# A change to a kernel

A Trainium2 kernel in raw Bass. Each change is traced through the code before it is run; then its result is given, and at the end why.

## The inputs

From the reference program:

~~~python
D_MODEL = 1024
BATCH = 1
SEQ = 256
DEPTH = 2
GRID_W = 64
CTX_LEN = 256
HEAD_DIM = 64
N_Q_HEADS = 8
N_KV_HEADS = 2
Q_PER_KV = N_Q_HEADS // N_KV_HEADS
ATTN_WIDTH = N_Q_HEADS * HEAD_DIM
KV_WIDTH = N_KV_HEADS * HEAD_DIM
N_FOURIER_GROUPS = 8
FOURIER_GROUP_DIM = 64
FOURIER_WIDTH = N_FOURIER_GROUPS * FOURIER_GROUP_DIM
MIX_WIDTH = ATTN_WIDTH + FOURIER_WIDTH
IN_WIDTH = ATTN_WIDTH + 2 * KV_WIDTH + FOURIER_WIDTH
WINDOW = 128
BLOCK = 128
FFN_HIDDEN = -(-8 * D_MODEL // (3 * 256)) * 256
ROPE_THETA = 10000.0
ROPE_PAIRS_PER_AXIS = HEAD_DIM // 4
RMS_EPS = 1e-6
N_MOD = 6
NEG_INF = -1e30
CHUNK = 64
D_RWKV = D_MODEL // 2
RWKV_HEAD = 64
RWKV_HEADS = D_RWKV // RWKV_HEAD
LORA_W = 64
LORA_A = 64
LORA_V = 32
LORA_G = 160
RWKV_GN_EPS = 64e-5
D_MLSTM = D_MODEL // 2
MLSTM_HEADS = 4
MLSTM_HEAD = D_MLSTM // MLSTM_HEADS
CONV_W = 4
MLSTM_NORM_EPS = 1e-5
D_FF = ((8 * D_MODEL // 3 + 255) // 256) * 256
NORM_EPS = 1e-6
HALF = 0.5
N_GATE = 2 * D_MODEL
def setup_inputs(seed=0):
    out = dict(first_inputs(seed))
    for name, value in second_inputs(seed + 1).items():
        if name != "x":
            out[name + "_2"] = value
    return out
def setup_inputs(seed=0):
    import zlib
    import numpy as np
    out = dict(_drawn_inputs(seed))
    spreads = {}
    factors = {'sink': 8.0,
     'rw_w_up_2': 4.106,
     'rw_a0_2': 3.311,
     'rw_k_k_2': 4.796,
     'rw_k_a_2': 2.863,
     'rw_gn_w_2': 3.502,
     'rw_gn_b_2': 7.171,
     'vres_bias_2': 62.32,
     'ml_conv_b_2': 8.0,
     'ml_i_bias_2': 64.0,
     'ml_norm_w_2': 3.248,
     'vres_down_2': 8.0,
     'vres_up_2': 8.0,
     'ffn2_norm_2': 3.263}
    for name, (base, spread) in spreads.items():
        noise = np.random.default_rng([zlib.crc32(name.encode()), seed]).standard_normal(out[name].shape)
        drawn = base * np.exp(spread * noise) if base else spread * noise
        out[name] = __import__('jax').numpy.asarray(drawn.astype(out[name].dtype))
    for name, factor in factors.items():
        out[name] = (out[name] * factor).astype(out[name].dtype)
    return out
~~~

## The kernel

This version passes the check below. Parts that the changes do not touch are left out, as marked.

~~~python
from contextlib import ExitStack
import numpy as np
import concourse.bass as bass
from concourse import mybir
F32 = mybir.dt.float32
F32R = mybir.dt.float32r
ALU = mybir.AluOpType
ACT = mybir.ActivationFunctionType
AX_X = mybir.AxisListType.X
P = 128
D = 1024
T = 256
KD = D // P
# ... lines 14 to 17 left out
HD = 64
# ... lines 19 to 22 left out
RMS_EPS, GN_EPS, ML_EPS = 1e-6, 64e-5, 1e-5
# ... lines 24 to 29 left out
ADA_FIRST = KD
ADA_EARLY = ADA_FIRST - 2
# ... lines 32 to 52 left out
C2, C2_N = spans([("ident", P), ("ones", P), ("headones", P), ("headsum", QT * 8), ("headrow", QT * P),
                  ("restart", T), ("strict", CHUNK), ("incl", CHUNK), ("low1", CHUNK), ("up1", CHUNK),
                  ("eye", CHUNK)] + [(f"lev{m}", CHUNK) for m in LEVELS]
                 + [("tri", T + P), ("seli", 4), ("self", 4),
                    ("eps_rms", 1), ("eps_gn", 1), ("eps_ml", 1), ("one", 1)])
V, V_N = spans([("c", 2 * KD), ("b_ada", LAYERS * NMOD)]
               + [(f"{n}{l}", KD) for n in ("pre_mix", "post_mix", "pre_ffn", "post_ffn", "ffn1", "mix", "ffn2",
# ... lines 60 to 67 left out
def constants():
# ... lines 69 to 82 left out
    norm = 1.0 / np.sqrt(T * HD)
    two = np.kron(np.eye(2), np.ones((HD, HD)))
    chc, chs = (np.kron(np.eye(2), f(ch) * norm) for f in (np.cos, np.sin))
# ... lines 86 to 109 left out
    c2 = dict(ident=np.eye(P), ones=np.ones((P, P)), headones=two, headsum=headsum.reshape(P, -1),
              headrow=headrow.reshape(P, -1),
              restart=np.broadcast_to((pos % CHUNK != 0).astype(np.float32), (P, T)),
              strict=tall(s < t), incl=tall(s <= t), low1=tall((s == t + 1) & (t % 2 == 0)), up1=block(1),
              eye=tall(s == t), tri=tri, seli=seli,
              eps_rms=np.full((P, 1), RMS_EPS), eps_gn=np.full((P, 1), GN_EPS), eps_ml=np.full((P, 1), ML_EPS),
              one=np.ones((P, 1)), **{f"lev{m}": block(m) for m in LEVELS}, **{"self": self_})
    side = lambda part, where: np.concatenate([part[n] for n in where], 1).astype(np.float32)
    return side(c1, C1), side(c2, C2)
class Steps:
    def __init__(self, names):
        self.place = {n: i + 1 for i, n in enumerate(names)}
        self.count = len(names)
    def at(self, name, rnd):
        return rnd * self.count + self.place[name]
def program(nc, wa, wd, c1_in, c2_in, vec_in, small_in, four_in, x_in, ctx_in, out):
    with ExitStack() as ctx:
        def sb(name, *shape, dtype=F32):
            return ctx.enter_context(nc.sbuf_tensor(name, [P, *shape], dtype))
        def sem(name):
            return ctx.enter_context(nc.semaphore(name))
        ring_a = sb("ring_a", 2, 2, KD, P)
# ... lines 132 to 139 stand in the diff
        c2 = sb("c2", C2_N)
        vec = sb("vec", V_N)
        mod = sb("mod", LAYERS * NMOD, 2)
        gain = sb("gain", LAYERS, 4, KD, 2)
        cs = sb("cs", KD, 2)
        omka = sb("omka", LAYERS * QT)
        ada_rows = sb("ada_rows", 2, 2 * P)
        vfirst = sb("vfirst", QT, T)
        h_hi, h_lo = (sb(n, KD, T, dtype=F32R) for n in ("h_hi", "h_lo"))
        t_hi, t_lo = (sb(n, 2, KD, P, dtype=F32R) for n in ("t_hi", "t_lo"))
        with nc.sbuf_tensor("work", [P, WORK], F32) as work:
            pass
        w_hi, w_lo = (sb(n, 2, 2, KD, P, dtype=F32R) for n in ("w_hi", "w_lo"))
        d_hi, d_lo = (sb(n, 2, KD, P, dtype=F32R) for n in ("d_hi", "d_lo"))
# ... lines 154 to 159 stand in the diff
            return vec[:, V[name][0] + k:V[name][0] + k + 1]
        top = [0]
        def place(*shape):
            n = int(np.prod(shape))
            v = work[:, top[0]:top[0] + n]
            top[0] += n
            assert top[0] <= WORK, top[0]
            if len(shape) == 1:
                return v
            if len(shape) == 2:
                return v.rearrange("p (a b) -> p a b", b=shape[1])
            return v.rearrange("p (a b c) -> p a b c", b=shape[1], c=shape[2])
        def units(v):
            return v.rearrange("p j (c t) -> p (j c) t", t=CHUNK)
        h2 = place(KD, 2 * T)
        mixin = h2
        rtmp = place(5, T)
        qr = place(QT, T)
        kall = place(2 * T)
        v_tok = place(4, P)
# ... lines 180 to 188 left out
        hn = work[:, top[0] - KD * T:top[0]].rearrange("p (a b) -> p a b", b=T)
# ... lines 190 to 208 left out
        gate_a, gate_b = nsq, z[:, MQ:MQ + KD, 1:T + 1]
# ... lines 210 to 216 left out
        xs, xt = tmp, khc
        rr, nu, yy, yq = ws, aoff, at_, xs
        small_y = place(8, UNITS)
        am, ee, pm = (v.rearrange("p a b -> p (a b)")[:, 0:2 * (T + P)].rearrange("p (a b) -> p a b", b=T + P)
                      for v in (bh, kh, ws))
        dn, ems = aoff[:, 0:2, :], aoff[:, 2:4, :]
        hN = aa
        hc = mv.rearrange("p a b -> p (a b)").rearrange("p (a b) -> p a b", b=T)
        rows4 = work[0:4, rows_at:rows_at + 3 * T].rearrange("p (a b) -> p a b", b=T)
        row_m, row_f, row_g = (rows4[:, i, :] for i in range(3))
        ya, yb = gg, bhc
        inv_norm = tmp[0:8, 3, :]
        umix = work[:, 6 * QT * T:8 * QT * T].rearrange("p (a b) -> p a b", b=T)
        a_loaded = [sem("a_loaded0"), sem("a_loaded1")]
        d_loaded = [sem("d_loaded0"), sem("d_loaded1")]
        a_used, d_used = sem("a_used"), sem("d_used")
        early_loaded = [sem(f"early_loaded{i}") for i in range(ADA_EARLY)]
        in_loaded, vec_loaded, c2_loaded, const_loaded, small_loaded, out_stored = (
            sem(n) for n in ("in_loaded", "vec_loaded", "c2_loaded", "const_loaded", "small_loaded", "out_stored"))
# ... lines 236 to 243 stand in the diff
        gu_done, dn_done, sg_ready, hid_mul, hid_rounded, hid_ready, ffn_out = (
            sem(n) for n in ("gu_done", "dn_done", "sg_ready", "hid_mul", "hid_rounded", "hid_ready", "ffn_out"))
        resid = sem("resid")
        rope_rot, rope_sin, rope_cos, rope_out = (sem(n) for n in ("rope_rot", "rope_sin", "rope_cos", "rope_out"))
        fo_dft, fo_fu, fo_ch, fo_fm, fo_w, fo_out = (
            sem(n) for n in ("fo_dft", "fo_fu", "fo_ch", "fo_fm", "fo_w", "fo_out"))
        at_sc, at_s, at_mx, at_nm, at_exp, at_den, at_rd, at_pn, at_tr, at_pt, at_pv, at_o = (
            sem(f"at_{n}") for n in ("sc", "s", "mx", "nm", "exp", "den", "rd", "pn", "tr", "pt", "pv", "o"))
        z_zero, kab = sem("z_zero"), sem("kab")
        rw_v, rw_a, rw_p, vres_v, vres_a, vres_p, lev_v, lev_a, lev_p, lev_g, ch_v, ch_a, ch_p = (
            sem(n) for n in ("rw_v", "rw_a", "rw_p", "vres_v", "vres_a", "vres_p", "lev_v", "lev_a", "lev_p", "lev_g",
                             "ch_v", "ch_a", "ch_p"))
        ml_v, ml_a, ml_p = (sem(n) for n in ("ml_v", "ml_a", "ml_p"))
        mh_arg, mh_s, mh_em, mh_nd, mh_am, mh_pm, mh_ee, mh_ems, mh_dn, mh_abs, mh_rc, mh_h = (
            sem(f"mh_{n}") for n in ("arg", "s", "em", "nd", "am", "pm", "ee", "ems", "dn", "abs", "rc", "h"))
        t_hi_ready, t_half, t_even, t_done, t_free = (
            sem(n) for n in ("t_hi_ready", "t_half", "t_even", "t_done", "t_free"))
        br_ready, br_part, br_free = (sem(n) for n in ("br_ready", "br_part", "br_free"))
        RV = Steps(["diff", "mix", "kk", "kq", "lw", "scan", "ka", "kp", "rkr", "rnmax", "rn", "l0", "kkn", "b", "bon",
# ... lines 263 to 276 left out
        n_id = {}
        order = []
        for l in range(LAYERS):
            order += [("pre_mix", l, 0), ("pre_mix", l, 1)]
# ... lines 281 to 286 left out
        split_id = {key: i for i, key in enumerate(k for k in order if k[0] in ("pre_ffn", "ffn1", "mix", "ffn2"))}
        n_two, onto_id = {}, {}
        for i, key in enumerate(order):
            n_id[key] = i
            if key[0] == "pre_mix":
                n_two[key] = len(n_two)
            if key[0] in ("post_mix", "post_ffn"):
                onto_id[key] = len(onto_id)
# ... lines 295 to 297 left out
        ada_parts = [("0", ADA_FIRST - ADA_EARLY), ("early", ADA_EARLY), ("B0", ADA_FILL), ("L0", 2 * ADA_STEP0), ("M00", ADA_FILL), ("M01", ADA_FILL),
# ... lines 299 to 303 left out
        assert n == LAYERS * NMOD // 2 and ada_from["M00"] >= NMOD // 2 and ada_from["B1"] >= NMOD // 2 + ADA_FIRST
# ... lines 305 to 338 left out
        def wait(eng, semaphore, value, i=None, step=2):
# ... lines 340 to 361 left out
        def _(sp):
            def load_a(c, slot, src, wait=True):
                if wait:
                    sp.wait_ge(a_used, c - 1)
                sp.dma_start(ring_a[:, slot].rearrange("p a b c -> p (a b c)"), src).then_inc(a_loaded[slot], 16)
            def load_d(d, slot, src, wait=True):
                if wait:
                    sp.wait_ge(d_used, d - 1)
                sp.dma_start(ring_d[:, slot].rearrange("p a b -> p (a b)"), src).then_inc(d_loaded[slot], 16)
# ... lines 371 to 405 left out
            sp.wait_ge(norm_out, n_id[("final", 0, 0)] + 1)
            sp.dma_start(out, nsq[:, :, :]).then_inc(out_stored, 16)
            sp.wait_ge(out_stored, 16)
        @block.gpsimd
        def _(pool):
            def rest_h(key):
                sid = split_id[key]
                for k in range(KD):
                    pool.wait_ge(hh_ready, sid * KD + k + 1)
                    nc.gpsimd.tensor_tensor(h_lo[:, k, :], nsq[:, k, :], h_hi[:, k, :].bitcast(F32), ALU.subtract)\
                        .then_inc(hl_ready if k < KD - 1 else norm_out, 1)
            for l, which in ((0, 0), (0, 1), (1, 0)):
                rest_h(("pre_ffn", l, which))
            pool.wait_ge(norm_out, n_id[("post_ffn", 1, 0)] + 1)
# ... lines 420 to 445 left out
        def _(act):
# ... lines 447 to 451 left out
            nc.scalar.activation(cs[:, :, :].rearrange("p k w -> p (k w)"),
                                 vec[:, V["c"][0]:V["c"][1]], ACT.Silu).then_inc(cs_ready, 1)
            def norm(key, src, call=None, ready=None, onto=None, first=None, also=None):
                n = n_id[key]
                if call is not None:
                    round_a(call, 0)
                if first is not None:
                    first()
                for i in range(PIECES):
                    k = slice(i * KD // PIECES, (i + 1) * KD // PIECES)
                    if ready is not None:
                        act.wait_ge(resid, PIECES * ready + i + 1)
                    if onto is not None and i < PIECES - 1:
                        act.wait_ge(onto_part, (PIECES - 1) * onto_id[onto] + i + 1)
                    elif onto is not None:
                        act.wait_ge(norm_out, n_id[onto] + 1)
                    nc.scalar.activation(nsq[:, k, :], src[:, k, :], ACT.Square).then_inc(norm_sq, 1)
                nc.scalar.activation(warm[:, n:n + 1], const("one"), ACT.Sqrt)
                if also is not None:
# ... lines 471 to 478 stand in the diff
                n = 16 * (c // 2 + 1)
                act.wait_ge(a_loaded[c % 2], n if i is None else i * 16 + n)
                wait(act, gu_done, t - 1, i)
                for part in range(2):
                    nc.scalar.copy(w_hi[:, f % 2, part], ring_a[:, c % 2, part]).then_inc(hi_a, 1)
            def round_d(call, f, i=None):
                d = call * FT + f
                n = 16 * (d // 2 + 1)
                act.wait_ge(d_loaded[d % 2], n if i is None else i * 16 + n)
                wait(act, dn_done, d - 1, i)
                nc.scalar.copy(d_hi[:, f % 2], ring_d[:, d % 2]).then_inc(hi_d, 1)
            def round_h(sid, modulated=None):
                for k in range(KD):
                    act.wait_ge(v_ready, sid * KD + k + 1)
                    if modulated is None:
                        nc.scalar.copy(h_hi[:, k, :], nsq[:, k, :]).then_inc(hh_ready, 1)
                    else:
                        gains, shift = modulated
                        nc.scalar.activation(nsq[:, k, :], hn[:, k, :], ACT.Identity, scale=gains(k), bias=shift(k))
                        nc.scalar.activation(h_hi[:, k, :], hn[:, k, :], ACT.Identity, scale=gains(k), bias=shift(k))\
# ... lines 499 to 523 left out
            def empty(stage, i, dst, cols=slice(0, T)):
                tile_ready(stage, i)
                src = ps[:, 4 + (tile0[stage] + i) % 2, cols]
                if len(dst.shape) == 3:
                    src = src.rearrange("p (a b) -> p a b", b=P)
                nc.scalar.copy(dst, src).then_inc(proj_free, 1)
# ... lines 530 to 539 left out
            def attention(call, l, which):
                n_keys = 2 * T if which == 0 else T
                def exps(u):
# ... lines 543 to 546 left out
                    nc.scalar.activation(probs[:, u % 2, 0:n_keys], s_sb[:, u % 2, 0:n_keys], ACT.Exp,
                                         bias=tiny[:, u % 2, 1:2], accum_out=tiny[:, u % 2, 2:3])
                    nc.scalar.activation(tiny[:, u % 2, 3:4], vcol("sink", l * 8 + h), ACT.Exp,
                                         bias=tiny[:, u % 2, 1:2]).then_inc(at_exp, 1)
# ... lines 551 to 578 left out
            for g in range(ADA_FIRST):
                ada(g)
                if g == ADA_FIRST - 4:
                    act.wait_ge(in_loaded, 32)
                    act.wait_ge(c2_loaded, 16)
                    norm(("pre_mix", 0, 0), x[:, :, :])
                if g == ADA_FIRST - 3:
                    norm(("pre_mix", 0, 1), xc)
# ... lines 587 to 589 left out
            for l in range(LAYERS):
                if l:
                    norm(("pre_mix", l, 0), x[:, :, :], onto=("post_ffn", 0, 0))
                    norm(("pre_mix", l, 1), xc, onto=("post_ffn", 0, 1))
                for which in range(2):
                    for k in range(KD):
                        act.wait_ge(norm_scaled, n_two[("pre_mix", l, which)] * KD + k + 1)
                        to = h2[:, k, token_cols(l, which)]
                        ins = nc.scalar.activation(to, to, ACT.Identity, bias=shift_of(l, 0, which)(k))
                    ins.then_inc(norm_out, 1)
# ... lines 600 to 618 left out
                for which in ([0, 1] if l == 0 else [0]):
                    act.wait_ge(proj_free, tile0[f"out1{l}"] + KD)
                    norm(("post_mix", l, which), mix[:, :, token_cols(l, which)])
# ... lines 622 to 624 left out
                    norm(("pre_ffn", l, which), x[:, :, :] if which == 0 else xc, call, onto=("post_mix", l, which),
# ... lines 626 to 630 left out
                    norm(("post_ffn", l, which), acc, also=lambda: nc.scalar.copy(
                        mix[:, :, token_cols(l, which)], acc).then_inc(ffn_out, 1))
            for l in range(LAYERS):
                norm(("ffn1", l, 0), x[:, :, :], 3 + 2 * l, ready=3 * l - 1 if l else None,
# ... lines 635 to 644 left out
                norm(("mix", l, 0), x[:, :, :], ready=3 * l, first=lambda: round_t(0))
# ... lines 646 to 651 left out
                def empty_t(t, i=None):
                    wait(act, t_done, l * NT2 + t + 1, i, 4)
                    to = z[:, t, 1:T + 1] if i is None else z[:, bass.ds(i * 4 + t, 1), 1:T + 1]
                    src = ps[:, 4 + t % 2, 0:T]
                    nc.scalar.activation(to, src if i is None else src.rearrange("p (a b) -> p a b", a=1), ACT.Copy)\
# ... lines 657 to 684 left out
                for j in range(QT):
                    ins = nc.scalar.activation(lw[:, j, :], ps[:, j // 2, j % 2 * T:j % 2 * T + T], ACT.Sigmoid,
                                               bias=vcol(f"w0{l}", j))
                ins.then_inc(rw_a, 1)
                act.wait_ge(rw_p, RP.at("la", l))
                for j in range(QT):
                    ins = nc.scalar.activation(aa[:, j, :], ps[:, 2 + j // 2, j % 2 * T:j % 2 * T + T], ACT.Sigmoid,
                                               bias=vcol(f"a0{l}", j))
# ... lines 693 to 698 left out
                if l:
                    act.wait_ge(vres_p, 1)
                    for j in range(QT):
                        ins = nc.scalar.activation(vg[:, j, :], ps[:, j // 2, j % 2 * T:j % 2 * T + T], ACT.Sigmoid,
                                                   bias=vcol("vbias1", j))
# ... lines 704 to 707 left out
                nc.scalar.activation(tmp[0:8, 3, :], ps[0:8, 2, 0:T], ACT.Sqrt).then_inc(rw_a, 1)
# ... lines 709 to 712 left out
                def to_tokens(dst, banks):
                    src = ps[:, banks:banks + 2, :].rearrange("p b (u c) -> p (b u) c", c=P)
                    d = units(dst).rearrange("p (u o) c -> p u o c", o=2)
                    for odd in range(2):
                        for h in range(2):
                            ins = nc.scalar.copy(d[h * 64:h * 64 + 64, :, odd, :],
                                                 src[odd * 64:odd * 64 + 64, :, h * 64:h * 64 + 64])
# ... lines 720 to 729 left out
                nc.scalar.activation(row_m, ps[0:4, 6, T:2 * T], ACT.Abs, bias=vcol(f"fb{l}", 0)[0:4]).then_inc(ml_a, 1)
# ... lines 731 to 733 left out
                nc.scalar.activation(row_m, row_m, ACT.Ln, bias=const("one")[0:4]).then_inc(ml_a, 1)
                empty_values(MV + 2)
                act.wait_ge(ml_v, MVS.at("c3", l))
                nc.scalar.activation(nsq[:, :, :], nsq[:, :, :], ACT.Silu).then_inc(ml_a, 1)
# ... lines 738 to 753 left out
                nc.scalar.activation(yb, ps[:, 2:4, :].rearrange("p a (b t) -> p (a b) t", t=T), ACT.Sqrt,
                                     bias=const("eps_ml"), scale=1.0 / P).then_inc(ml_a, 1)
# ... lines 756 to 774 left out
                nc.scalar.activation(small_y[:, 4, :], small_y[:, 3, :], ACT.Sqrt, bias=const("eps_gn"),
                                     scale=1.0 / HD).then_inc(rw_a, 1)
                act.wait_ge(rw_p, RP.at("yT", l))
                src = ps[0:64, 0:4, :].rearrange("p b (u c) -> p (b u) c", c=P)
                for h in range(2):
                    ins = nc.scalar.copy(units(tmp)[h * 64:h * 64 + 64, :, :], src[:, :, h * 64:h * 64 + 64])
# ... lines 781 to 783 left out
                norm(("ffn2", l, 0), x[:, :, :], 4 + 2 * l, ready=3 * l + 1)
                round_h(split_id[("ffn2", l, 0)])
                ffn(4 + 2 * l)
            norm(("final", 0, 0), x[:, :, :], ready=3 * LAYERS - 1)
        @block.vector
        def _(dve):
# ... lines 790 to 792 left out
                ins = nc.vector.tensor_scalar(omka[:, l * QT:(l + 1) * QT], vec[:, ka0:ka1], -1.0, 1.0,
                                              ALU.mult, ALU.add)
            ins.then_inc(kab, 1)
            b0 = V["b_ada"][0]
            def ada(g, i=None):
                u, at = g % 2, g * 2
                dve.wait_ge(ada_turned, g + 1 if i is None else i * 2 + (g + 1))
                to = slice(at, at + 2) if i is None else bass.ds(i * 4 + at, 2)
                bias = slice(b0 + at, b0 + at + 2) if i is None else bass.ds(i * 4 + (b0 + at), 2)
                nc.vector.tensor_tensor(
                    mod[:, to, :], ps[:, 4 + u, T:T + 4].rearrange("p (a b) -> p a b", b=2),
                    vec[:, bias][:, :, None].to_broadcast([P, 2, 2]), ALU.add).then_inc(ada_free, 1)
            def gains(done, chunks, which):
                dve.wait_ge(ada_free, chunks)
                parts = [(1, "pre_mix", 1.0), (2, "post_mix", 0.0), (4, "pre_ffn", 1.0), (5, "post_ffn", 0.0)]
                for l, i in which:
                    part, name, plus = parts[i]
                    v0, v1 = V[f"{name}{l}"]
                    ins = nc.vector.scalar_tensor_tensor(
                        gain[:, l, i], mod[:, l * NMOD + part * KD:l * NMOD + (part + 1) * KD, :], plus,
# ... lines 813 to 829 stand in the diff
                    for i in range(PIECES + 1):
                        if i < PIECES:
                            for k in range(i * step, (i + 1) * step):
                                ins = scale(k)
                            ins.then_inc(onto_scaled, 1)
                        if i:
                            ks = slice((i - 1) * step, i * step)
                            dve.wait_ge(onto_scaled, PIECES * m + i)
                            nc.vector.tensor_tensor(onto[:, ks, :], onto[:, ks, :], dst[:, ks, :], ALU.add)\
                                .then_inc(onto_part if i < PIECES else norm_out, 1)
                    return
                for k in range(KD):
                    ins = scale(k)
                    if shifted:
                        ins.then_inc(norm_scaled, 1)
                if not shifted:
                    ins.then_inc(norm_out, 1)
            def rest_a(call, f, i=None):
                c, t = chunk0[f"ffn{call}"] + f, call * FT + f
                for part in range(2):
                    n = 2 * t + part + 1
                    dve.wait_ge(hi_a, n if i is None else i * 4 + n)
                    ins = nc.vector.tensor_tensor(w_lo[:, f % 2, part], ring_a[:, c % 2, part],
                                                  w_hi[:, f % 2, part].bitcast(F32), ALU.subtract)
                ins.then_inc(a_used, 1)
            def rest_d(call, f, i=None):
                d = call * FT + f
                wait(dve, hi_d, d + 1, i)
                nc.vector.tensor_tensor(d_lo[:, f % 2], ring_d[:, d % 2], d_hi[:, f % 2].bitcast(F32), ALU.subtract)\
                    .then_inc(d_used, 1)
            def norm_split(key, src, call=None, gains=None):
                n, sid = n_id[key], split_id[key]
# ... lines 862 to 874 stand in the diff
                rest_a(call, 1)
                rest_d(call, 0)
                def tile(f, i=None):
                    t = call * FT + f
                    wait(dve, sg_ready, t + 1, i)
                    nc.vector.tensor_tensor(hid[:, f % 2, :], sg[:, f % 2, :], ps[:, 4 + f % 2, T:2 * T], ALU.mult)\
                        .then_inc(hid_mul, 1)
                    wait(dve, hid_mul, t + 1, i)
                    wait(dve, dn_done, t - 1, i)
                    nc.vector.tensor_copy(hid_hi[:, f % 2, :], hid[:, f % 2, :]).then_inc(hid_rounded, 1)
                    wait(dve, hid_rounded, t + 1, i)
                    nc.vector.tensor_tensor(hid_lo[:, f % 2, :], hid[:, f % 2, :], hid_hi[:, f % 2, :].bitcast(F32),
                                            ALU.subtract).then_inc(hid_ready, 1)
                    if f + 2 < FT:
                        rest_a(call, f + 2, i)
                    if f + 1 < FT:
                        rest_d(call, f + 1, i)
                tile(0)
                tile(1)
                with dve.Fori(0, FT // 2 - 2) as i:
# ... lines 895 to 898 left out
            def attention(call, l, which):
# ... lines 900 to 917 left out
                def normalise(u):
# ... lines 919 to 923 left out
                    nc.vector.reciprocal(tiny[:, r, 5:6], tiny[:, r, 4:5]).then_inc(at_rd, 1)
# ... lines 925 to 938 left out
            for l in range(LAYERS):
                def modulation():
                    for g in range(ADA_FIRST - 3, ADA_FIRST):
                        ada(g)
                    gains(1, ADA_FIRST, [(0, 0)])
                if l == 0:
                    with dve.Fori(0, ADA_FIRST // 2 - 2) as i:
                        ada(0, i)
                        ada(1, i)
                    ada(ADA_FIRST - 4)
                    dve.wait_ge(in_loaded, 32)
                norm(("pre_mix", l, 0), x, gain_of(l, 0, 0), h2[:, :, 0:T], shifted=True,
                     also=modulation if l == 0 else None)
                norm(("pre_mix", l, 1), xc, gain_of(l, 0, 1), h2[:, :, T:2 * T], shifted=True)
# ... lines 953 to 955 left out
                cos, sin = (const1(n)[:, None, :].to_broadcast([P, 5, T]) for n in ("cos", "sin"))
# ... lines 957 to 968 left out
                gains(2 * l + 2, ada_from[f"M{l}0"], [(0, 1), (0, 2), (0, 3)] if l == 0 else [(1, 1), (1, 2)])
                for which in ([0, 1] if l == 0 else [0]):
                    res = x[:, :, :] if which == 0 else xc
                    mixed = mix[:, :, token_cols(l, which)]
                    norm(("post_mix", l, which), mixed, gain_of(l, 1, which), hn, onto=res)
                    dve.wait_ge(norm_out, n_id[("post_mix", l, which)] + 1)
# ... lines 975 to 979 left out
                    if (l, which) == (0, 1):
                        gains(3, ada_from["B1"], [(1, 0)])
                    if l == 1:
                        gains(5, LAYERS * NMOD // 2, [(1, 3)])
                    ffn(2 * l + which)
                    dve.wait_ge(ffn_out, 2 * l + which + 1)
                    norm(("post_ffn", l, which), mixed, gain_of(l, 3, which), hn, onto=res)
# ... lines 987 to 997 left out
            dve.wait_ge(norm_out, n_id[("post_ffn", 1, 0)] + 1)
            for l in range(LAYERS):
# ... lines 1000 to 1026 left out
                for j in range(QT):
                    ins = nc.vector.tensor_tensor_scan(lcum[:, j, :], const("restart"), lw[:, j, :], 0.0,
# ... lines 1029 to 1057 left out
                nc.vector.reciprocal(inv_norm, tmp[0:8, 3, :]).then_inc(rw_v, 1)
# ... lines 1059 to 1074 left out
                pc = units(e1)[:, :, CHUNK - 1:CHUNK].to_broadcast([P, UNITS, CHUNK])
# ... lines 1076 to 1078 left out
                for tap in range(4):
                    if tap:
                        dve.wait_ge(ml_v, MVS.at(f"c{tap - 1}", l))
                    for k in range(2 * QT):
                        zz = z[:, MQ + k, 1:T + 1 - tap]
                        if tap == 0:
                            ins = nc.vector.tensor_scalar(nsq[:, k, :], zz, vcol(f"tap3{l}", k),
                                                          vcol(f"conv_b{l}", k), ALU.mult, ALU.add)
                        else:
                            ins = nc.vector.scalar_tensor_tensor(nsq[:, k, tap:T], zz, vcol(f"tap{3 - tap}{l}", k),
                                                                 nsq[:, k, tap:T], ALU.mult, ALU.add)
# ... lines 1090 to 1099 left out
                ones_row = const("one")[0:4].to_broadcast([4, T])
# ... lines 1101 to 1110 left out
                def masked(dst, bank, mask):
                    return nc.vector.tensor_tensor(
                        dst.rearrange("p j (c t) -> p j c t", t=CHUNK),
                        ps[:, bank:bank + 2, :].rearrange("p b (j c t) -> p (b j) c t", c=NC_, t=CHUNK),
                        const(mask)[:, None, None, :].to_broadcast([P, QT, NC_, CHUNK]), ALU.mult)
                def next_level(i):
                    nc.vector.tensor_tensor(
                        units(aoff), units(at_), const(f"lev{LEVELS[i]}")[:, None, :].to_broadcast([P, UNITS, CHUNK]),
                        ALU.mult).then_inc(lev_g, 1)
                eye = const("eye")[:, None, :].to_broadcast([P, UNITS, CHUNK])
# ... lines 1121 to 1125 left out
                nc.vector.tensor_tensor(units(xt), units(at_),
                                        const("up1")[:, None, :].to_broadcast([P, UNITS, CHUNK]), ALU.mult)\
# ... lines 1128 to 1137 left out
                for h in range(5):
                    r = l * 4 + h
                    if h < 4:
# ... lines 1141 to 1143 left out
                        nc.vector.tensor_tensor(am[:, h % 2, :], ps[:, h % 2, 0:T + P], const("tri"), ALU.add)\
# ... lines 1145 to 1151 left out
                    if h >= 1:
# ... lines 1153 to 1161 left out
                        nc.vector.reciprocal(dn[:, o, :], dn[:, o, :]).then_inc(mh_rc, 1)
# ... lines 1163 to 1168 left out
                def standardise(j):
                    nc.vector.reciprocal(yb[:, j, :], yb[:, j, :]).then_inc(ml_v, 1)
# ... lines 1171 to 1193 left out
                for c in range(NC_):
# ... lines 1195 to 1197 left out
                    else:
                        dve.wait_ge(ch_v, CV.at("s", step - 1))
                        nc.vector.tensor_tensor(
                            sdec, state[:, c % 2],
                            e1[:, :, c * CHUNK + CHUNK - 1:c * CHUNK + CHUNK].to_broadcast([P, QT, HD]),
# ... lines 1203 to 1216 left out
                wide_stat = lambda i: small_y[:, i, :][:, :, None].to_broadcast([P, UNITS, HD])
# ... lines 1218 to 1228 left out
                nc.vector.reciprocal(stat(5), stat(4)).then_inc(rw_v, 1)
# ... lines 1230 to 1264 left out
            norm(("final", 0, 0), x, lambda k: vcol("final", k), nsq)
        @block.tensor
        def _(pe):
            ones, ident = const("ones"), const("ident")
# ... lines 1269 to 1274 left out
                if n is not None:
                    pe.wait_ge(early_loaded[n], 16)
                    tiles, done = early[:, n], ada_early
                else:
                    c = ada_chunk(g)
                    chunk_here(c, c % 2)
                    tiles, done = ring_a[:, c % 2], a_used
                if g >= 2:
                    pe.wait_ge(ada_free, g - 1)
                for k in range(KD):
                    if k == KD // 2 and halfway is not None:
                        ada_turn(halfway)
                    mm = nc.tensor.matmul(ps[0:2, 4 + u, 0:T].rearrange("p (a b) -> p a b", b=P), cs[:, k, :],
                                          tiles[:, :, k, :], start=(k == 0), stop=(k == KD - 1))
                mm.then_inc(done, 1)
            def ada_turn(g):
                u = g % 2
                pe.wait_ge(ada_row, g + 1)
                for h in range(2):
                    mm = nc.tensor.matmul(ps[:, 4 + u, T + 2 * h:T + 2 * h + 2], ada_rows[0:2, u, h * P:(h + 1) * P],
# ... lines 1295 to 1307 stand in the diff
                nc.tensor.matmul(out, hi, to_lo, start=False, stop=False, skip_group_check=True)
                return nc.tensor.matmul(out, lo, to_hi, start=False, stop=stop, skip_group_check=True)
            def split_here(key, k):
                if k < KD - 1:
                    pe.wait_ge(hl_ready, split_id[key] * (KD - 1) + k + 1)
                else:
                    pe.wait_ge(norm_out, n_id[key] + 1)
            def ffn(call, key):
                c0, d0 = chunk0[f"ffn{call}"], call * FT
                def gate_up(f, i=None):
                    c, t = c0 + f, d0 + f
                    wait(pe, a_used, c + 1, i)
                    if f >= 2 or call:
                        wait(pe, hid_mul, t - 1, i)
                    for k in range(KD):
                        if f == 0:
                            split_here(key, k)
                        for part in range(2):
                            mm = split_product(ps[:, 4 + f % 2, part * T:part * T + T],
                                               (w_hi[:, f % 2, part, k, :], w_lo[:, f % 2, part, k, :],
# ... lines 1328 to 1394 left out
            def attention(call, l, which):
# ... lines 1396 to 1407 left out
                def turn(u):
# ... lines 1409 to 1412 left out
                    for b in range(n_keys // P):
                        mm = nc.tensor.transpose(ps[:, 2 + u % 2, b * P:(b + 1) * P], pn[:, u % 2, b * P:(b + 1) * P],
                                                 ident)
# ... lines 1416 to 1422 left out
                    nb = n_keys // P
                    for b in range(nb):
                        mm = nc.tensor.matmul(ps[half, 6 + w % 2, 0:P], v_tok[:, 4 - nb + b, half], pt[:, u % 2, b, :],
                                              start=(b == 0), stop=(b == nb - 1))
                    mm.then_inc(at_pv, 1)
                scores(0)
                for u in range(18):
                    if u + 1 < 16:
                        scores(u + 1)
                    g = ada_step(l, which, u)
                    if g is not None:
                        ada(g)
                        if g > ada_from[f"L{l}"]:
                            ada_turn(g - 1)
                    if 1 <= u <= 16:
                        turn(u - 1)
                    if u >= 2:
                        values(u - 2)
            ada(0)
# ... lines 1442 to 1449 stand in the diff
                if l:
                    norm(("pre_mix", l, 0))
                    norm(("pre_mix", l, 1))
# ... lines 1453 to 1458 stand in the diff
                pe.wait_ge(ada_free, ada_from[f"L{l}"])
                stage, n_q = f"proj1{l}", (2 * T, T)[l]
                for i in range(10):
                    if i == 0:
                        project(stage, i, h2, slice(0, 2 * T))
                    elif i <= QT:
                        project(stage, i, h2, slice(0, n_q))
                    else:
                        project_tokens(stage, i, h2, 4 if i == QT + 1 else n_q // P)
                    if i == 6:
                        pe.wait_ge(proj_free, tile0[stage] + 5)
                        pe.wait_ge(const_loaded, 32)
                        for j in range(5):
                            mm = nc.tensor.matmul(ps[:, j // 2, j % 2 * T:j % 2 * T + T], const1("rot"), raw[:, j, 0:T],
                                                  start=True, stop=True)
                        mm.then_inc(rope_rot, 1)
                for which in ([0, 1] if l == 0 else [0]):
                    fourier(fcall, l, which)
                    attention(fcall, l, which)
# ... lines 1478 to 1483 left out
                for which in ([0, 1] if l == 0 else [0]):
                    norm(("post_mix", l, which))
# ... lines 1486 to 1493 left out
                    norm(("pre_ffn", l, which))
# ... lines 1495 to 1497 left out
                    norm(("post_ffn", l, which))
            heads = [(slice(0, 64), 0), (slice(64, 128), 1)]
            for l in range(LAYERS):
                norm(("ffn1", l, 0))
                ffn(3 + 2 * l, ("ffn1", l, 0))
                norm(("mix", l, 0))
# ... lines 1504 to 1570 left out
                hs = const("headsum")
# ... lines 1572 to 1578 left out
                hr = const("headrow")
# ... lines 1580 to 1583 left out
                for j in range(QT):
                    mm = nc.tensor.matmul(ps[:, 2 + j // 2, half(j)], const("headones"), bon[:, j, :],
                                          start=True, stop=True)
                mm.then_inc(rw_p, 1)
                def to_tokens(src, bank):
                    for j in range(QT):
                        for b in range(2):
                            mm = nc.tensor.transpose(ps[:, bank + j // 2, (j % 2 * 2 + b) * P:(j % 2 * 2 + b + 1) * P],
                                                     src[:, j, b * P:(b + 1) * P], ident)
# ... lines 1593 to 1598 left out
                nc.tensor.matmul(ps[0:4, 6, 0:T], const("seli"), z[:, MISC, 1:T + 1], start=True, stop=True)
                nc.tensor.matmul(ps[0:4, 6, T:2 * T], const("self"), z[:, MISC, 1:T + 1], start=True, stop=True)\
# ... lines 1601 to 1631 left out
                def front(h):
                    r, o = l * 4 + h, h % 2
                    pick = ident[0:4, h:h + 1]
# ... lines 1635 to 1637 left out
                    for b in range(2):
                        c = slice(0, T) if b == 0 else slice(T, T + P)
                        w = c.stop - c.start
                        nc.tensor.matmul(ps[:, o, c], g[:, b * P:(b + 1) * P], pick.to_broadcast([4, w]),
                                         start=True, stop=False)
                        mm = nc.tensor.matmul(ps[:, o, c], pick.to_broadcast([4, P]), neg_m[:, b * P:T],
# ... lines 1644 to 1647 left out
                    for b in range(2):
                        c = slice(0, T) if b == 0 else slice(T, T + P)
                        mm = nc.tensor.matmul(ps[:, 2 + o, c], nsq[:, QT + h, b * P:(b + 1) * P], nsq[:, h, b * P:T],
# ... lines 1651 to 1654 left out
                    nc.tensor.matmul(ps[:, 4 + o, 0:T], pick.to_broadcast([4, P]), f_m, start=True, stop=True)\
                        .then_inc(mh_em, 1)
                front(0)
                for h in range(4):
# ... lines 1659 to 1664 left out
                    for c0_, left in ((0, lambda b: mv[:, b, h * P:(h + 1) * P]), (T, lambda b: ones)):
# ... lines 1666 to 1672 left out
                for j in range(QT):
                    mm = nc.tensor.matmul(ps[:, j // 2, half(j)], ones, hN[:, j, :], start=True, stop=True)
# ... lines 1675 to 1677 left out
                for j in range(QT):
                    mm = nc.tensor.matmul(ps[:, 2 + j // 2, half(j)], ones, hN[:, j, :], start=True, stop=True)
# ... lines 1680 to 1728 left out
                for u in range(UNITS):
                    j, c = u // NC_, u % NC_
                    mm = nc.tensor.transpose(ps[0:64, u // 4, u % 4 * P:(u % 4 + 1) * P],
                                             yy[:, j, c * CHUNK:(c + 1) * CHUNK], ident)
# ... lines 1733 to 1757 left out
                norm(("ffn2", l, 0))
                ffn(4 + 2 * l, ("ffn2", l, 0))
            norm(("final", 0, 0))
# ... lines 1761 to 1770 left out
def lay_out(a):
# ... lines 1772 to 1811 left out
    for l in range(LAYERS):
        for name, src in (("pre_mix", "norm_pre_mix"), ("post_mix", "norm_post_mix"), ("pre_ffn", "norm_pre_ffn"),
# ... lines 1814 to 1817 left out
            vec[f"{name}{l}"] = columns(a[src][l].reshape(-1))
# ... lines 1819 to 1821 left out
        for name, src in (("ib", "ml_i_bias_2"), ("fb", "ml_f_bias_2")):
            vec[f"{name}{l}"] = np.concatenate([a[src][l], zeros(P - 4)])[:, None]
# ... lines 1824 to 1844 left out
~~~

## The check

Each version is built for the chip and then run in the instruction-level simulator with its race detector on. The run must end, and the outputs must be finite and agree with the reference within bounds. A version can fail by a data race, a semaphore race, a deadlock, NaN or inf, wrong values, a read of memory that it has not written, or a refusal by the build. The simulator fills memory that was never written with NaN and refuses most reads of bytes that still belong to an earlier tile. The race detector takes semaphore waits and drains, with what follows from them, as order. Queue order serves between TensorE's matmuls and transposes, except in the row-tile case below; on another engine it does not order a compute instruction's write after an earlier compute instruction's read, whatever the distance. It also counts as data races, when nothing orders them, two engines on one PSUM bank and 32-partition quadrant, reads included; two matmuls from different row tiles of one tiling mode into one bank and quadrant; and two Pool instructions in which different Q7 cores both read or both write the same 16 partitions, the cores being counted from each operand's start partition. A wait on an engine's compute instruction covers its earlier compute instructions. Most reads of SBUF or PSUM bytes last written under another tensor's name are refused, padding included.

## Change 1, to the kernel above

~~~diff
--- before.py
+++ after.py
@@ -132,8 +132,9 @@
         ring_d = sb("ring_d", 2, KD, P)
         x = sb("x", KD, T)
         nsq = sb("nsq", KD, T)
-        nrt = sb("nrt", T)
-        rstd = sb("rstd", T)
+        nrt = sb("nrt", 2)
+        ninv = sb("ninv", 2)
+        diag = sb("diag", 2, P)
         warm = sb("warm", 32)
         sg = sb("sg", 2, T)
         hid = sb("hid", 2, T)
@@ -154,6 +155,7 @@
         hid_hi, hid_lo = (sb(n, 2, T, dtype=F32R) for n in ("hid_hi", "hid_lo"))
         SPLIT = 3 * 2 * 2 * KD * P + 2 * 2 * T
         ps = ctx.enter_context(nc.psum_tensor("ps", [P, 8, 512], F32))
+        rstd = ps[:, 7, 0:T]
         def const(name):
             return c2[:, C2[name][0]:C2[name][1]]
         def vcol(name, k):
@@ -236,8 +238,9 @@
         cs_ready, ada_early, ada_row, ada_turned, ada_free, gain_ready = (
             sem(n) for n in ("cs_ready", "ada_early", "ada_row", "ada_turned", "ada_free", "gain_ready"))
         onto_scaled, onto_part = sem("onto_scaled"), sem("onto_part")
-        norm_sq, norm_sum, norm_rt, norm_rstd, norm_scaled, norm_out = (
-            sem(n) for n in ("norm_sq", "norm_sum", "norm_rt", "norm_rstd", "norm_scaled", "norm_out"))
+        norm_sq, norm_sum, norm_rt, norm_inv, norm_diag, norm_rstd, norm_scaled, norm_out = (
+            sem(n) for n in ("norm_sq", "norm_sum", "norm_rt", "norm_inv", "norm_diag", "norm_rstd", "norm_scaled",
+                             "norm_out"))
         proj_ready, proj_free = sem("proj_ready"), sem("proj_free")
         hi_a, hi_d, v_ready, hh_ready, hl_ready = (
             sem(n) for n in ("hi_a", "hi_d", "v_ready", "hh_ready", "hl_ready"))
@@ -471,8 +474,8 @@
                     also()
                 act.wait_ge(norm_sum, n + 1)
                 if n:
-                    act.wait_ge(norm_rstd, n)
-                nc.scalar.activation(nrt[:, :], ps[:, 6, 0:T], ACT.Sqrt, bias=const("eps_rms"),
+                    act.wait_ge(norm_inv, n)
+                nc.scalar.activation(nrt[:, :], ps[:, 6, 0:2], ACT.Sqrt, bias=const("eps_rms"),
                                      scale=1.0 / D).then_inc(norm_rt, 1)
             def round_a(call, f, i=None):
                 c, t = chunk0[f"ffn{call}"] + f, call * FT + f
@@ -813,17 +816,22 @@
                         vec[:, v0:v1][:, :, None].to_broadcast([P, KD, 2]), ALU.add, ALU.mult)
                 ins.then_inc(gain_ready, 1)
                 dve.wait_ge(gain_ready, done)
+            def inverse(n):
+                nc.vector.reciprocal(ninv[:, :], nrt[:, :]).then_inc(norm_inv, 1)
+                dve.wait_ge(norm_inv, n + 1)
+                nc.vector.tensor_tensor(diag[:, :, :], const("ident")[:, None, :].to_broadcast([P, 2, P]),
+                                        ninv[:, :][:, :, None].to_broadcast([P, 2, P]), ALU.mult).then_inc(norm_diag, 1)
             def norm(key, src, gains, dst, shifted=False, onto=None, also=None):
                 n = n_id[key]
                 if n_two.get(key):
                     dve.wait_ge(norm_scaled, n_two[key] * KD)
                 dve.wait_ge(norm_rt, n + 1)
-                nc.vector.reciprocal(rstd[:, :], nrt[:, :]).then_inc(norm_rstd, 1)
+                inverse(n)
                 if also is not None:
                     also()
                 dve.wait_ge(norm_rstd, n + 1)
                 def scale(k):
-                    return nc.vector.scalar_tensor_tensor(dst[:, k, :], src[:, k, :], gains(k), rstd[:, :],
+                    return nc.vector.scalar_tensor_tensor(dst[:, k, :], src[:, k, :], gains(k), rstd,
                                                           ALU.mult, ALU.mult)
                 if onto is not None:
                     m, step = onto_id[key], KD // PIECES
@@ -862,13 +870,13 @@
                 if call is not None:
                     rest_a(call, 0)
                 dve.wait_ge(norm_rt, n + 1)
-                nc.vector.reciprocal(rstd[:, :], nrt[:, :]).then_inc(norm_rstd, 1)
+                inverse(n)
                 dve.wait_ge(norm_rstd, n + 1)
                 for k in range(KD):
                     if gains is None:
-                        ins = nc.vector.tensor_tensor(hn[:, k, :], src[:, k, :], rstd[:, :], ALU.mult)
+                        ins = nc.vector.tensor_tensor(hn[:, k, :], src[:, k, :], rstd, ALU.mult)
                     else:
-                        ins = nc.vector.scalar_tensor_tensor(nsq[:, k, :], src[:, k, :], gains(k), rstd[:, :],
+                        ins = nc.vector.scalar_tensor_tensor(nsq[:, k, :], src[:, k, :], gains(k), rstd,
                                                              ALU.mult, ALU.mult)
                     ins.then_inc(v_ready, 1)
             def ffn(call):
@@ -1295,13 +1303,22 @@
                                           ident[0:2, 0:2], start=True, stop=True)
                 mm.then_inc(ada_turned, 1)
             def norm(key):
+                square_sums(key)
+                spread(key)
+            def square_sums(key):
                 n = n_id[key]
                 if n:
                     pe.wait_ge(norm_rt, n)
                 for k in range(KD):
                     pe.wait_ge(norm_sq, PIECES * n + k * PIECES // KD + 1)
-                    mm = nc.tensor.matmul(ps[:, 6, 0:T], ones, nsq[:, k, :], start=(k == 0), stop=(k == KD - 1))
+                    for h in range(2):
+                        mm = nc.tensor.matmul(ps[:, 6, h:h + 1], nsq[:, k, h * P:(h + 1) * P], ones[:, 0:1],
+                                              start=(k == 0 and h == 0), stop=(k == KD - 1), skip_group_check=True)
                 mm.then_inc(norm_sum, 1)
+            def spread(key):
+                pe.wait_ge(norm_diag, n_id[key] + 1)
+                nc.tensor.matmul(rstd, ones, diag[:, :, :].rearrange("p a b -> p (a b)"), start=True, stop=True)\
+                    .then_inc(norm_rstd, 1)
             def split_product(out, parts, start, stop):
                 hi, lo, to_hi, to_lo = parts
                 nc.tensor.matmul(out, hi, to_hi, start=start, stop=False, skip_group_check=True)
@@ -1442,8 +1459,11 @@
             pe.wait_ge(c2_loaded, 16)
             for g in range(1, ADA_FIRST):
                 ada(g, g - 1)
-                if g >= ADA_FIRST - 3 and g < ADA_FIRST - 1:
-                    norm(("pre_mix", 0, g - (ADA_FIRST - 3)))
+                if g == ADA_FIRST - 3:
+                    square_sums(("pre_mix", 0, 0))
+                if g == ADA_FIRST - 2:
+                    spread(("pre_mix", 0, 0))
+                    square_sums(("pre_mix", 0, 1))
             ada_turn(ADA_FIRST - 1)
             fcall = 0
             for l in range(LAYERS):
@@ -1453,6 +1473,8 @@
                     pe.wait_ge(hid_mul, 2 * FT)
                 for g in fill(f"B{l}"):
                     ada(g)
+                if l == 0:
+                    spread(("pre_mix", 0, 1))
                 for g in fill(f"B{l}"):
                     ada_turn(g)
                 pe.wait_ge(norm_out, n_id[("pre_mix", l, 1)] + 1)
~~~

### Trace

1. Hunks in order.
- `nrt` shrinks to [P,2], SBUF `rstd` goes, and `ninv` [P,2] and `diag` [P,2,P] come in.
- `rstd` becomes `ps[:, 7, 0:T]`, half of bank 7.
- Semaphores `norm_inv` and `norm_diag` are added.
- ACT's Sqrt reads `ps[:, 6, 0:2]` and waits on `norm_inv`.
- DVE gains `inverse(n)`, used in `norm` and `norm_split`, and its scale ops read `rstd` from PSUM.
- PE `norm` is split into `square_sums` (bank 6, columns 0 and 1) and `spread` (bank 7).
- At start-up the two halves are placed apart: spread(0) after `ada(6, 5)`, and spread(1) after the B0 `ada` calls.

2. Arithmetic. `matmul(ps[:, 6, h:h + 1], nsq[:, k, h*P:(h+1)*P], ones[:, 0:1])` gives, on partition m, the sum over features of the square for token h*128+m. K=128, M=128, N=1. Eight k trips add up to the sum over D. ACT forms sqrt(sum/D + eps) per token. `diag[p,h,c]` = ident[p,c]·ninv[p,h]. `ones`.T @ diag puts ninv[c,h] at column h*128+c on every partition. That is the old rstd row layout, T=256 columns. Off-diagonal terms are zero times a finite number, so no NaN enters.

3. Do two column groups in one bank keep their partial sums? `start=(k == 0 and h == 0)`. At k=0,h=0 the start clears the has_written bits of all of bank 6 on four quadrants and writes column 0. At k=0,h=1 there is no start, the bit of column 1 is clear, so it overwrites. At k=1..7 both bits are set and both add. The Trainium skill's PSUM page names this idiom: start only on the first matmul in the bank, with disjoint columns. Nothing else is issued to bank 6 between k=0 and k=7. `skip_group_check=True` is given, and `stop` comes at k=7 for both.

4. Operand legality. `scalar_tensor_tensor(dst, src, gains(k), rstd)` has one PSUM tensor. Are the `src` operands all SBUF? They are `x`, `xc` and `mixed` (a slice of `mix`, where `acc` was copied), none of them named on `ps`; the shown post_ffn call passes `mixed`, not `acc`. `gains(k)` is a pointer scalar. Destinations are `h2`, `hn` and `nsq`. Reciprocal and the diag product stay in SBUF with all inputs at partition 0. The spread matmul writes 256 fp32, half a bank. Space falls by about 1000 bytes, and two semaphores join roughly 110, below the 256 on the core, of which some are reserved.

5. First reads. `ninv` is written by the reciprocal, then `dve.wait_ge(norm_inv, n + 1)` precedes the product. `const("ident")` on DVE in inverse(0): DVE has waited `norm_rt` ≥ 1, which ACT raises after its own `act.wait_ge(c2_loaded, 16)`, so the load is ordered. PE waits `c2_loaded` before the g loop, which covers `ones`. `rstd` columns 0..255 are all written before `norm_rstd` n+1.

6. Reuse from norm n to n+1.
- Bank 6: `square_sums` waits `norm_rt` ≥ n, so ACT's previous read is done.
- `nrt`: ACT waits `norm_inv` ≥ n, the previous reciprocal, its only shown reader.
- `ninv`: the next reciprocal overwrites what the diag product read. Queue order alone is not enough on DVE. But DVE waited `norm_rstd` n+1, which PE raises after `norm_diag` n+1, the product's own completion. Ordered.
- `diag`: the PE read is complete at the same `norm_rstd` wait.
- `rstd`: spread(n+1) waits `norm_diag` n+2, signalled by a DVE compute instruction behind all scale reads of norm n, and a wait on an engine's compute instruction covers its earlier compute instructions.

7. Bank 7 has other users: attention writes `ps[half, 6 + w % 2, 0:P]`, and omitted stages may use it. Can an old ACT or DVE read collide with `spread`? `norm_diag` covers earlier DVE work. It follows `norm_rt`, which covers ACT work issued before that Sqrt. So old bank 7 readers are ordered. Can a later PE write collide with the scale reads? After a norm, PE shows ada in banks 4/5, gate_up in 4/5, the projections emptied from `4 + ... % 2`, and `square_sums` in bank 6. Attention follows `pe.wait_ge(norm_out, n_id[("pre_mix", l, 1)] + 1)`, raised behind every scale. Transposed and recurrent stages follow `split_here`, whose last wait is `norm_out`, downstream of all `v_ready`. The down product's banks lie in omitted lines; `acc` must span KD·T = 2048 fp32, four banks, and it too follows `split_here`.

8. Start-up, with ADA_FIRST = 8. DVE does ada 0..3 in the loop, then ada(4), so `ada_free` can reach 5. PE at g=5: `ada(5, 4)` needs ada_free ≥ 4 and row 5; then square_sums(0). ACT issues norm 0 after ada(4); it gets `norm_sum` 1 and raises `norm_rt` 1. DVE runs inverse(0), then modulation, waiting `ada_turned` 6.
PE at g=6: ada(6) needs ada_free ≥ 5, present. ada_turn(5) needs row 6, from ACT's ada(5), which sits behind norm 0 only. Turned reaches 6. spread(0) needs `norm_diag` 1, which DVE issued before modulation. square_sums(1) needs `norm_rt` 1 and the squares of norm 1, issued by ACT after ada(5).
PE at g=7: ada(7) needs ada_free ≥ 6, from DVE ada(5), which had turned 6. ada_turn(6) and ada_turn(7) need rows 7 and 8, behind ACT's norm 1, whose waits are `norm_sum` 2 and `norm_inv` 1. Both arrive. Modulation ends, and DVE passes `norm_rstd` 1.

9. spread(1) sits after B0's `ada` calls. g=8 needs ada_free ≥ 7 and g=9 needs 8, both from modulation, which precedes DVE's second norm. The size of ADA_FILL is not printed; the calls run ahead of their turns, so a third would need ada_free 9 before any turn in the earlier version also. DVE's norm 1 waits its own `norm_scaled` 8, then `norm_rt` 2, raises `norm_diag` 2 and waits `norm_rstd` 2. PE reaches spread(1) before `ada_turn(8)`, so no row from ACT is needed first. No cycle. For l=1 both pre_mix norms are whole, and `if l == 0` guards the late spread, so each key spreads once and in order.

10. Later norms now block PE until DVE reaches `inverse`. Could DVE be waiting there for PE work behind the norm? For post_mix, DVE's `gains` waits for chunks before M{l}0, turned earlier. For post_ffn it waits `ffn_out`, which ACT raises in `also` before waiting for sums. For pre_ffn, `rest_a(call, 0)` needs `hi_a` from `round_a`, run at the front of ACT's norm and bound to a gate_up of an earlier ffn. The M fills' turns lie in lines 1486 to 1493 or 1495 to 1497, omitted, as is DVE's side at 975 to 979; if a turn stood behind norm(pre_ffn) while DVE wanted it first, this would hang. Nothing printed shows that.

11. Semaphore producers: `norm_inv` and `norm_diag` only DVE, `norm_rstd` only PE now, each one per norm. Waits n+1 match ids from 0, and ACT's `norm_inv` ≥ n at n=1 means inverse(0).

12. Weighing: no fault was found. The riskiest new access is the DVE read of `rstd` in shared bank 7, closed by `pe.wait_ge(norm_diag, n_id[key] + 1)` before its overwrite and by the `norm_out` waits before other bank 7 use. The remaining risk is the unseen fill order of step 10 and unseen bank 7 users. The forecast is that the version passes.

Verdict before the run: it passes the check (chance of passing: 87 in 100).

### Result

The version passed the check.

## Why change 1 passed

A near version failed with a data race:

~~~text
PsumBankConflict: PSUM bank conflict (core 0): PE WRITE(ps) and the earlier DVE READ(ps) both use PSUM bank 6, partitions 0-31, and nothing orders them: the earlier instruction is DVE instruction #262 and engine PE is only synchronized with DVE instructions through #257.
[cut]
~~~

From that version to this one:

~~~diff
--- before.py
+++ after.py
@@ -156,5 +156,5 @@
         SPLIT = 3 * 2 * 2 * KD * P + 2 * 2 * T
         ps = ctx.enter_context(nc.psum_tensor("ps", [P, 8, 512], F32))
-        rstd = ps[:, 6, T:2 * T]
+        rstd = ps[:, 7, 0:T]
         def const(name):
             return c2[:, C2[name][0]:C2[name][1]]
~~~

`square_sums` for the next norm may write bank 6 while DVE is still scaling the current one. It waits for `norm_rt` ≥ n and for the squares, and neither waits for all scale reads. In the `onto` norms, ACT squares a piece after one `onto_part`, while DVE may still have later `scale(k)` calls to issue. What keeps this right is `rstd = ps[:, 7, 0:T]`: the sums use bank 6, the scale reads use bank 7. Bank 7 is rewritten by `spread` only after `pe.wait_ge(norm_diag, n_id[key] + 1)`, and DVE raises that count behind the previous norm's scales.

The near version had `rstd = ps[:, 6, T:2 * T]`. Disjoint columns did not help: its message reports a PE write and a DVE read on bank 6, partitions 0-31, with PE synchronised only through DVE #257 while the read is #262. The likely pair is a `square_sums` matmul against a scale read of an `onto` norm. At start-up this pair is ordered, because the first norm's scales wait for `ada_turn(7)`, issued after `square_sums(("pre_mix", 0, 1))`.

The deciding rule is bank × quadrant, not address. The check text and the Trainium skill's PSUM page both state it.

On a chip. No chip run of this version is shown, and a pass in the simulator leaves that open.

The trace in hindsight. The forecast was right. Step 7 decided it: it asks whether a later PE write can meet the scale reads and puts `square_sums` in bank 6, apart from `rstd` in bank 7. Step 6 supplies the `norm_diag` order for rewriting bank 7. The trace did not spell out that partial `onto` squares let the next sums start during the scales, which makes the bank choice decisive. Steps 7, 9 and 10 rested partly on left-out lines: other users of bank 7, the size of `ADA_FILL` and the M fills' turns. The pass settles those for the simulator: no conflict and no hang occurred there.

To carry over. When a vector operand moves from SBUF to PSUM, check every TensorE write to that bank and quadrant against each of its reads, including the next round's early partial work; separate columns do not order them.
